# A change to a kernel

A Trainium2 kernel in raw Bass. Each change is traced through the code before it is run; then its result is given, and at the end why.

## The inputs

From the reference program:

~~~python
D_MODEL = 1024
BATCH = 1
SEQ = 1024
DEPTH = 2
N_META = 16
H_A = 4
QK_NOPE = 128
QK_ROPE = 64
V_DIM = 128
Q_LORA = 256
KV_LORA = 128
ROPE_THETA = 10000.0
Q_BLOCK = 128
H_B = 8
N_B = 64
RW = H_B * N_B
DECAY_LORA = 64
AAA_LORA = 64
GATE_LORA = 128
VRES_LORA = 32
RWKV_GN_EPS = 64e-5
MIX = H_A * V_DIM + RW
MLA_COLS = Q_LORA + KV_LORA + QK_ROPE
RWKV_COLS = 3 * RW + 2 * DECAY_LORA + 2 * AAA_LORA + GATE_LORA
IN_COLS = MLA_COLS + RWKV_COLS
N_GROUPS = 4
EXPERTS_PER_GROUP = 8
N_EXPERTS = N_GROUPS * EXPERTS_PER_GROUP
TOP_K = 2
E_HID = 256
MOE_BLOCK = 128
DN_ALPHA = (2 * DEPTH) ** 0.25
DN_BETA = (8 * DEPTH) ** -0.25
LN_EPS = 1e-5
RMS_EPS = 1e-6
DEPTH_2 = 1
CHUNK = 64
ATT_WIDTH = D_MODEL // 2
N_DIFF_HEADS = 4
DIFF_HEAD_DIM = ATT_WIDTH // (2 * N_DIFF_HEADS)
GMLP_WIDTH = D_MODEL - ATT_WIDTH
N_GMLP_GROUPS = 4
GMLP_GROUP_DIM = GMLP_WIDTH // N_GMLP_GROUPS
GMLP_CHUNK = 128
IN_WIDTH = 3 * ATT_WIDTH + 2 * GMLP_WIDTH
D_FF = 2816
CONV_WIDTH = 3
def setup_inputs(seed=0):
    out = dict(first_inputs(seed))
    for name, value in second_inputs(seed + 1).items():
        if name != "x":
            out[name + "_2"] = value
    return out
def setup_inputs(seed=0):
    import zlib
    import numpy as np
    out = dict(_drawn_inputs(seed))
    spreads = {}
    factors = {'mla_q_norm': 5.829,
     'mla_out_norm': 3.084,
     'rwkv_w2': 2.949,
     'rwkv_k_k': 6.218,
     'rwkv_k_a': 3.461,
     'rwkv_gn_g': 8.0,
     'rwkv_gn_b': 3.307,
     'moe_b_group': 8.0,
     'moe_b_expert': 8.0,
     'lambda_q1_2': 21.937,
     'lambda_k1_2': 28.874,
     'lambda_q2_2': 33.386}
    for name, (base, spread) in spreads.items():
        noise = np.random.default_rng([zlib.crc32(name.encode()), seed]).standard_normal(out[name].shape)
        drawn = base * np.exp(spread * noise) if base else spread * noise
        out[name] = __import__('jax').numpy.asarray(drawn.astype(out[name].dtype))
    for name, factor in factors.items():
        out[name] = (out[name] * factor).astype(out[name].dtype)
    return out
~~~

## The kernel

This version passes the check below. Parts that the changes do not touch are left out, as marked.

~~~python
import math
from contextlib import ExitStack
from itertools import groupby
import numpy as np
import concourse.bass as bass
from concourse import mybir
ALU = mybir.AluOpType
ACT = mybir.ActivationFunctionType
AX = mybir.AxisListType
F32 = mybir.dt.float32
I32 = mybir.dt.int32
F32R = mybir.dt.float32r
SB = 53000
DEPTH, D, SEQ, NMETA = 2, 1024, 1024, 16
L = SEQ + NMETA
C, NT = 104, 10
H, HP = 52, 116
# ... lines 18 to 61 left out
    for lv in range(6):
# ... lines 63 to 117 left out
        self.line, self.handle, self.step, self.value, self.final = line, line.handle, step, {}, False
    def tick(self, *event):
        self.line.n += self.step
        assert self.value.setdefault(event, self.line.n) == self.line.n, event
        return self.handle, self.step
# ... lines 123 to 154 left out
        self.base = (nc.sbuf_base + 31) // 32 * 32
# ... lines 156 to 159 left out
    def c(self, name, step=1):
# ... lines 161 to 199 left out
def mms(e, mats):
    for out, a, b, start, stop in mats:
        made = e.matmul(out, a, b, start=start, stop=stop)
    return made
# ... lines 204 to 215 left out
        self.P, self.n, self.key, self.x, self.gt, self.bt = P, n, key, x[0:n, :], gt[0:n, :], bt[0:n, :]
        self.dv, self.ac = counts
# ... lines 218 to 240 left out
    P.cr = P.region(CW, "consts")
    for n, (o, w) in COFF.items():
        P.K[n] = P.cr[:, o:o + w]
# ... lines 244 to 249 left out
    P.top = mark + 6 * L
    m.cos, m.sin = P.region(L, "cos"), P.region(L, "sin")
    P.top = mark + 9 * L
# ... lines 253 to 255 left out
    P.top = mark
def positions_sp(e, P):
    e.dma_start(P.pos.pi[0:64, :], rows(P.T["positions"][0], 64)).then_inc(*P.d("pos_in").tick(0))
def positions_store(e, P):
    m, T, out = P.pos, P.T, P.d("cossin_out")
    e.wait_ge(*P.c("pos_dve").at(0, "cos"))
    e.dma_start(T["cossin"][:, 0:L], m.cos[0:64, :]).then_inc(*out.tick(0, "cos"))
    e.wait_ge(*P.c("pos_act").at(0, "sin"))
    e.dma_start(T["cossin"][:, L:2 * L], m.sin[0:64, :]).then_inc(*out.tick(0, "sin"))
# ... lines 265 to 273 left out
def positions_dve(e, P, part):
    m, dv, ac = P.pos, P.c("pos_dve"), P.c("pos_act")
    n = 64
    pi, a, k, r, co = m.pi[0:n, :], m.ang[0:n, :], m.k[0:n, :], m.r[0:n, :], m.cos[0:n, :]
    if part == 0:
# ... lines 279 to 283 left out
        e.tensor_copy(a[:, NMETA:L], pi).then_inc(*dv.tick(0, "float"))
# ... lines 285 to 310 left out
    m, dv, ac = P.pos, P.c("pos_dve"), P.c("pos_act")
# ... lines 312 to 321 left out
    P.top = mark
# ... lines 323 to 360 left out
    m, dv, ac = P.emb, P.c("emb_dve"), P.c("emb_act")
# ... lines 362 to 395 left out
        for half in range(2):
# ... lines 397 to 475 left out
    P.top = first
    m.vf, m.v1, m.v0 = P.region2(4, 416, "vfirst"), P.region2(4, 32, "v1"), P.region(4, "v0")
    m.rn = [P.region2(NT, 2, "rnorm") for _ in range(2)]
    P.top = first + 2 * L
    m.sq, m.gate = P.region(L, "sq"), P.region(416, "gate")
    P.top = first + 2 * L + 1536
    m.v2, m.t32 = P.region(512, "v2"), P.region(416, "t32")
    P.top = mark
# ... lines 484 to 487 left out
    P.top = mark
# ... lines 489 to 507 left out
def front_sp(e, P, li):
    m, rw, T, into, pre = P.frt, P.rw, P.T, P.d("frt_in"), P.d("pre_in")
    x = small_numbers(li)
    def angles():
        if li == 0:
            positions_store(e, P)
        for o in range(2):
            part = slice(64 * o, 64 * o + 64)
            e.dma_start(m.cos[part, :], T["cossin"][:, 0:L]).then_inc(*P.d("frt_cs_in").tick(li, "cos", o))
            e.dma_start(m.sin[part, :], T["cossin"][:, L:2 * L]).then_inc(*P.d("frt_cs_in").tick(li, "sin", o))
# ... lines 518 to 534 left out
    for n, g, here in front_order(li):
# ... lines 536 to 543 left out
        for number, name in here:
            kind = name[0]
            if kind in ("turn pe", "turn q", "kn", "qn"):
                t0, tn = GROUPS[name[-1]]
                piece, _ = staged(turned_name(name))
# ... lines 549 to 558 left out
            elif kind == "v":
                i, piece = name[1], staged(name)[0]
                e.wait_ge(*P.c("frt_act").at(li, "small", number))
                e.dma_start(T["vm"][:, 512 * i:512 * i + 512], m.pair[piece][0:C].rearrange("p a t -> p (a t)")[:, 0:512]
                            ).then_inc(*P.d(f"frt_o{piece}_out").tick(li, name))
# ... lines 564 to 586 left out
def front_pe(e, P, li):
    m, rw, pe, dv, ac, prj = P.frt, P.rw, P.c("frt_pe"), P.c("frt_dve"), P.c("frt_act"), P.c("prj_pe")
# ... lines 589 to 599 left out
    for n, g, here in front_order(li):
# ... lines 601 to 606 left out
        mms(e, [y for k in range(8) for y in three(out, w.at(k), P.hT.at(k, slice(t0, t0 + tn)), k == 0, k == 7)]
            ).then_inc(*prj.tick(li, n, g))
        for number, name in here:
# ... lines 610 to 615 left out
            if kind == "sum q":
                e.wait_ge(*ac.at(li, "square", 1))
                mats = per_token(ps, [m.sums[0], m.sums[1]], 1, P.K["ones"][:, 0:1])
            elif kind == "sum kv":
                e.wait_ge(*ac.at(li, "square", 2))
                mats = per_token(ps, [m.sums[2]], 1, P.K["ones"][:, 0:1])
            elif kind in ("scale q", "scale kv"):
                which = kind == "scale kv"
                e.wait_ge(*dv.at(li, "rms", which))
                mats = spread(ps, [(slice(0, 128), m.rt[which])], name[1])
            elif kind == "turn pe":
                e.wait_ge(*P.c("prj_act").at(li, "out", BLOCK["pe", 0], name[1]))
                mats = [(ps[0:64, 0:tn], P.K["rot2"][0:64, 0:64], P.kpe[0:64, cs], True, True)]
            elif kind == "kn":
# ... lines 630 to 632 left out
                mats = [(ps[:, 0:tn], m.wkv[:, 256 * name[1]:256 * name[1] + 128], P.ckv[:, cs], True, True)]
            elif kind in ("qp", "qn"):
# ... lines 635 to 638 left out
                mats = [(ps[:, 0:tn], m.wuq[:, j, c0:c0 + 128], P.cq[:, j, cs], j == 0, j == 1) for j in range(2)]
            elif kind == "turn q":
                e.wait_ge(*ac.at(li, "small", x["qp", name[1], name[2]]))
                mats = [(ps[:, 0:tn], P.K["rot2"], m.out[staged(turned_name(name))[0]].x[:, 0, 0:tn], True, True)]
            elif kind == "v":
                i = name[1]
                mats = [(ps[0:C, :].rearrange("p (h e) -> p h e", h=4), P.ckv[:, C * i:C * i + C], wv, True, True)]
            elif kind == "low":
# ... lines 647 to 649 left out
                mats = [(ps[0:32, 0:tn], m.v1[:, j, :], rw.v[:, j, cs], j == 0, j == 3) for j in range(4)]
            elif kind == "gate":
                tn, j = GROUPS[name[1]][1], name[2]
                e.wait_ge(*ac.at(li, "small", x["low", name[1]]))
                mats = [(ps[:, 0:tn], m.v2[0:32, 128 * j:128 * j + 128], m.t32[0:32, 0:tn], True, True)]
            elif kind == "sum k":
                e.wait_ge(*ac.at(li, "square k", name[1]))
                mats = per_token(ps, [m.sq], 2, P.K["blk"][:, 0:128:64])
            else:
                j = name[1]
                e.wait_ge(*dv.at(li, "rnorm", j))
                mats = spread(ps, [(slice(64 * o, 64 * o + 64), m.rn[j % 2][:, :, o]) for o in range(2)], name[2])
            mms(e, mats).then_inc(*pe.tick(li, "small", number))
def front_act(e, P, li):
    m, rw, pe, dv, ac, prj = P.frt, P.rw, P.c("frt_pe"), P.c("frt_dve"), P.c("frt_act"), P.c("prj_act")
# ... lines 665 to 675 left out
    for n, g, here in front_order(li):
# ... lines 677 to 692 left out
        if kind == "u" and g == 2:
# ... lines 694 to 696 left out
            if j == 0:
                for piece in range(4):
                    e.wait_ge(*P.d(f"frt_o{piece}_out").end(li))
            e.activation(P.u[:, j, :], m.pt[n % 2][:, 1:L + 1], ACT.Copy, scale=m.mu[:, 2, j:j + 1]).then_inc(
# ... lines 701 to 723 left out
        for number, name in earlier:
            if name[0] in ("turn pe", "turn q"):
                t0, tn = GROUPS[name[-1]]
                piece, before = staged(turned_name(name))
                part = slice(0, 64 if name[0] == "turn pe" else 128)
                src = P.kpe[part, t0:t0 + tn] if name[0] == "turn pe" else m.out[piece].x[part, 0, 0:tn]
                e.wait_ge(*dv.at(li, "turned", number))
                e.activation(m.out[piece].hi[part, 0, 0:tn], src, ACT.Copy).then_inc(*ac.tick(li, "hi", number))
        earlier = here
        for number, name in here:
# ... lines 734 to 737 left out
            if kind in ("kn", "qp", "qn", "v"):
                piece, before = staged(name)
                if before:
                    e.wait_ge(*P.d(f"frt_o{piece}_out").at(li, before))
            if kind in ("kn", "qn"):
                tn = GROUPS[name[2]][1]
                e.activation(m.out[piece].hi[:, 0, 0:tn], ps[:, 0:tn], ACT.Copy).then_inc(*ac.tick(li, "hi", number))
            elif kind == "qp":
                tn = GROUPS[name[2]][1]
                e.activation(m.out[piece].x[:, 0, 0:tn], ps[:, 0:tn], ACT.Copy).then_inc(*ac.tick(li, "small", number))
            elif kind == "v":
                e.activation(m.pair[piece][0:C].rearrange("p a t -> p (a t)")[:, 0:512], ps[0:C, :], ACT.Copy).then_inc(
# ... lines 750 to 772 left out
def front_dve(e, P, li):
    m, rw, pe, dv, ac, prj = P.frt, P.rw, P.c("frt_pe"), P.c("frt_dve"), P.c("frt_act"), P.c("prj_dve")
# ... lines 775 to 779 left out
    for b in range(2):
        e.memset(m.pt[b][:, 0:1], 0.0).then_inc(*dv.tick(li, "left", b))
        e.memset(m.pt[b][:, L + 1:L + 2], 0.0).then_inc(*dv.tick(li, "right", b))
    e.memset(rw.rk8, 0.0).then_inc(*dv.tick(li, "zero"))
    def shifted(n, which):
# ... lines 785 to 788 left out
        if which == 0:
            e.wait_ge(*ac.at(li, "mid", n))
            e.scalar_tensor_tensor(o, p[:, 0:L], m.mu[:, 0, j:j + 1], o, ALU.mult, ALU.add).then_inc(
                *dv.tick(li, "prev", n))
        else:
            e.wait_ge(*dv.at(li, "prev", n))
            e.scalar_tensor_tensor(o, p[:, 2:L + 2], m.mu[:, 1, j:j + 1], o, ALU.mult, ALU.add).then_inc(
                *dv.tick(li, "next", n))
    earlier, turned = [], None
    for n, g, here in front_order(li):
# ... lines 799 to 812 left out
        for number, name in earlier:
            if name[0] in ("turn pe", "turn q"):
                t0, tn = GROUPS[name[-1]]
                to = m.out[staged(turned_name(name))[0]]
                part = slice(0, 64 if name[0] == "turn pe" else 128)
                src = P.kpe[part, t0:t0 + tn] if name[0] == "turn pe" else to.x[part, 0, 0:tn]
                e.wait_ge(*ac.at(li, "hi", number))
                e.tensor_tensor(to.lo[part, 0, 0:tn], src, to.hf[part, 0, 0:tn], ALU.subtract).then_inc(
                    *dv.tick(li, "rest", number))
        earlier = here
        for number, name in here:
# ... lines 824 to 839 left out
                e.tensor_tensor(vf, vf, v, ALU.subtract).then_inc(*dv.tick(li, "dv", g_, j))
# ... lines 841 to 857 left out
            elif kind in ("kn", "qn"):
                to = m.out[staged(name)[0]]
                e.wait_ge(*ac.at(li, "hi", number))
                e.tensor_tensor(to.lo[:, 0, 0:tn], ps[:, 0:tn], to.hf[:, 0, 0:tn], ALU.subtract).then_inc(
# ... lines 862 to 891 left out
MASKS = {14: 0, 15: 1, 16: 2, 18: 3, 20: 4, 22: 5}
BY_ACT = {2, 7, 8, 9} | {11 + 3 * lv for lv in range(5)} | {25 + 4 * x + n for x in range(2) for n in (0, 1, 3)}
ODD = [(slice(64 * o, 64 * o + 64), slice(64 * o, 64 * o + H)) for o in range(2)]
def scan_mem(P):
    rw = P.rw
    P.top = rw.saved
    P.scan = []
    for d in range(2):
# ... lines 900 to 905 left out
        last, P.top = P.top, first
        m.T1, m.TT, m.XX = P.region2(8, H, "T"), P.region2(8, H, "TT"), P.region2(8, H, "XX")
        m.rh = P.region(416, "rh")[:, 0:256]
        m.LM = [P.region2(8, H, "lm") for _ in range(2)]
# ... lines 910 to 912 left out
        m.ak, m.ab = P.region3(8, 2, H, "Ak"), P.region3(8, 2, H, "Ab")
# ... lines 914 to 917 left out
        m.qmask = bc(P.K["qf" if d == 0 else "qb"][0:HP, :].unsqueeze(1), [HP, 4, 2 * H])
        m.lmask = P.K["mf" if d == 0 else "mb"]
        P.scan.append(m)
def rounds():
    for n in range(STEPS * NT + STAGGER):
        turns_ = []
        for d in range(2):
            step, ph = divmod(n - STAGGER * d, STEPS)
# ... lines 926 to 928 left out
        for k, (_, d, step, phases) in enumerate(turns_):
# ... lines 930 to 938 left out
def half(d, step, ch):
    t0 = chunk(d, step).start + H * ch
    return slice(t0, t0 + H)
def by_chunk(x):
    return x.rearrange("p j (c t) -> p j c t", c=2)
def scan_bank(P, d, step, use):
    return P.ps[2 * d + (USES * step + use) % 2]
def scan_free(e, P, li, d, step, use):
    step, use = divmod(USES * step + use - 2, USES)
    if step >= 0:
        e.wait_ge(*P.c("scan_act" if use in BY_ACT else "scan_dve").at(li, d, step, "ev", use))
def squares(ps):
    return ps[:, 0:8 * H].rearrange("p (u t) -> p u t", t=H)
def level_of(phase):
    return 1 + (phase - 16) // 2, phase % 2 == 1
def with_state(ps, m, S, ch, row, terms):
    mats = []
    for j in range(4):
        jc, hs = slice(64 * j, 64 * j + 64), slice(H * ch, H * ch + H)
        for q, r in ODD:
            mats.append((ps[r, jc], m.kr[q, j, row, hs], S[q, j, :], True, False))
        for n, (x, y) in enumerate(terms):
            for q, r in ODD:
                mats.append((ps[r, jc], x[r, 4 * ch + j, row, :], y[r, jc], False, n == len(terms) - 1))
    return mats
def turns(e, P, pairs):
    made = []
# ... lines 966 to 968 left out
    return mms(e, made)
def scan_pe(e, P, li, d, step, ph):
    rw, pe, dv, ac, po = P.rw, P.c("scan_pe"), P.c("scan_dve"), P.c("scan_act"), P.c("scan_pool")
    m, sl, key = P.scan[d], chunk(d, step), (li, d, step)
    if ph == 0:
        out = [scan_bank(P, d, step, use)[:, 0:416].rearrange("p (j t) -> p j t", t=C) for use in range(2)]
        for use in range(2):
# ... lines 976 to 981 left out
    if ph == 3:
        scan_free(e, P, li, d, step, 2)
        b = scan_bank(P, d, step, 2)
        turns(e, P, [(b[r, 256 * ch + 64 * j:256 * ch + 64 * j + 64], rw.v[q, j, half(d, step, ch)])
                   for ch in range(2) for j in range(4) for q, r in ODD]).then_inc(*pe.tick(*key, 2))
    if 12 <= ph < 14:
        e.wait_ge(*dv.at(*key, "kr1" if ph == 12 else "hb0"))
        mat = 1 if ph == 12 else 0
        for ch in range(2):
            use = 2 * ph - 21 + ch
            b, hs = scan_bank(P, d, step, use), slice(H * ch, H * ch + H)
            scan_free(e, P, li, d, step, use)
            mms(e, [(b[r, 2 * H * j:2 * H * j + 2 * H].rearrange("p (a t) -> p a t", a=2),
                     m.hb[q, mat, j, hs], m.kr[q, j, :, hs], True, True) for j in range(4) for q, r in ODD]
                ).then_inc(*pe.tick(*key, use))
    if ph == 14:
        for k in range(2):
            b = scan_bank(P, d, step, 7 + k)
            scan_free(e, P, li, d, step, 7 + k)
            turns(e, P, [(b[r, 256 * ch + 64 * j:256 * ch + 64 * j + 64], m.hb[q, k, j, H * ch:H * ch + H])
                       for ch in range(2) for j in range(4) for q, r in ODD]).then_inc(*pe.tick(*key, 7 + k))
        scan_free(e, P, li, d, step, 9)
        e.wait_ge(*po.at(*key, "rka"))
        mms(e, [(scan_bank(P, d, step, 9)[32 * d:32 * d + 8, 0:C], rw.rk8[:, j, :], m.aa[:, j, :], j == 0, j == 3)
                for j in range(4)]).then_inc(*pe.tick(*key, 9))
    if ph == 15:
        scan_free(e, P, li, d, step, 10)
        e.wait_ge(*po.at(*key, "lm", 0))
        b = squares(scan_bank(P, d, step, 10))
        turns(e, P, [(b[r, u, :], m.LM[0][r, u, :]) for u in range(8) for q, r in ODD]).then_inc(*pe.tick(*key, 10))
    if 16 <= ph < 26:
        lv, second = level_of(ph)
        base = 8 + 3 * lv
        if not second:
            b = squares(scan_bank(P, d, step, base))
            scan_free(e, P, li, d, step, base)
            e.wait_ge(*po.at(*key, "lm", lv))
            e.wait_ge(*dv.at(*key, "T", lv - 1))
            mms(e, [(b[r, u, :], m.LM[lv % 2][r, u, :], m.T1[r, u, :], True, True) for u in range(8) for q, r in ODD]
                ).then_inc(*pe.tick(*key, base))
        else:
            e.wait_ge(*ac.at(*key, "ev", base))
            if lv < 5:
                b = squares(scan_bank(P, d, step, base + 1))
                scan_free(e, P, li, d, step, base + 1)
                mms(e, [(b[r, u, :], m.TT[r, u, :], m.XX[r, u, :], True, True) for u in range(8) for q, r in ODD]
                    ).then_inc(*pe.tick(*key, base + 1))
            use = base + 2 if lv < 5 else base + 1
            b = squares(scan_bank(P, d, step, use))
            scan_free(e, P, li, d, step, use)
            mms(e, [(b[r, u, :], m.XX[r, u, :], m.TT[r, u, :], True, True) for u in range(8) for q, r in ODD]
                ).then_inc(*pe.tick(*key, use))
    if ph >= 26:
        x, part = divmod(ph - 26, 3)
        ch, S, use = m.chunks[x], m.S[x], 25 + 4 * x
        if part == 0:
            scan_free(e, P, li, d, step, use)
            e.wait_ge(*(dv.at(*key, "fS", x) if step or x else dv.at(li, d, "S0")))
            if x == 0:
                e.wait_ge(*ac.at(*key, "ev", 2))
                e.wait_ge(*dv.at(*key, "ev", 6))
            mms(e, with_state(scan_bank(P, d, step, use), m, S, ch, 0, [(m.ak, m.vt[:, ch, :])])).then_inc(
                *pe.tick(*key, use))
        if part == 1:
            b = scan_bank(P, d, step, use + 1)
            scan_free(e, P, li, d, step, use + 1)
            if x == 0:
                e.wait_ge(*dv.at(*key, "T", 5))
            e.wait_ge(*ac.at(*key, "ev", use))
            mms(e, [(b[r, 64 * j:64 * j + 64], m.TT[r, 4 * ch + j, :], m.rh[r, 64 * j:64 * j + 64], True, True)
                    for j in range(4) for q, r in ODD]).then_inc(*pe.tick(*key, use + 1))
        if part == 2:
            b = scan_bank(P, d, step, use + 2)
            mats = []
            for j in range(4):
                jc = slice(64 * j, 64 * j + 64)
                mats += [(b[q, jc], m.tm[r, 0, ch, jc], m.vt[r, ch, jc], True, False) for q, r in ODD]
                mats += [(b[q, jc], m.tm[r, 1, ch, jc], m.uu[r, jc], False, True) for q, r in ODD]
            scan_free(e, P, li, d, step, use + 2)
            e.wait_ge(*ac.at(*key, "ev", use + 1))
            mms(e, mats).then_inc(*pe.tick(*key, use + 2))
            scan_free(e, P, li, d, step, use + 3)
            mms(e, with_state(scan_bank(P, d, step, use + 3), m, S, ch, 1, [(m.ak, m.vt[:, ch, :]), (m.ab, m.uu)])
                ).then_inc(*pe.tick(*key, use + 3))
def scan_act(e, P, li, d, step, ph):
    rw, pe, dv, ac = P.rw, P.c("scan_pe"), P.c("scan_dve"), P.c("scan_act")
    m, sl, key = P.scan[d], chunk(d, step), (li, d, step)
    def take(out, view, use):
        e.wait_ge(*pe.at(*key, use))
        e.activation(out, view, ACT.Copy).then_inc(*ac.tick(*key, "ev", use))
    if ph == 1:
        e.wait_ge(*dv.at(*key, "ev", 0))
        e.activation(m.sig, m.sig, ACT.Tanh, scale=0.5).then_inc(*ac.tick(*key, "sig"))
        e.wait_ge(*dv.at(*key, "ev", 1))
        e.activation(m.aa, m.aa, ACT.Tanh, scale=0.5).then_inc(*ac.tick(*key, "aa"))
    if ph == 5:
        take(m.vt[0:HP].rearrange("p c n -> p (c n)"), scan_bank(P, d, step, 2)[0:HP, :], 2)
# ... lines 1079 to 1082 left out
        e.activation(m.eK, m.x1 if d == 0 else m.cs, ACT.Exp, scale=-KAPPA if d == 0 else KAPPA).then_inc(
            *ac.tick(*key, "eK"))
    if ph == 8:
        e.activation(m.ea, m.cs if d == 0 else m.x1, ACT.Exp, scale=-KAPPA).then_inc(*ac.tick(*key, "ea"))
    if ph == 9:
        e.wait_ge(*dv.at(*key, "f"))
        e.activation(m.f, m.f, ACT.Exp, scale=-0.5 * KAPPA).then_inc(*ac.tick(*key, "f"))
    if ph == 14:
        for k in range(2):
            take(m.tm[0:HP, k, :, :].rearrange("p c n -> p (c n)"), scan_bank(P, d, step, 7 + k)[0:HP, :], 7 + k)
        take(rw.bon[d][:, sl], scan_bank(P, d, step, 9)[32 * d:32 * d + 8, 0:C], 9)
    if 16 <= ph < 26 and not level_of(ph)[1]:
        use = 8 + 3 * level_of(ph)[0]
        take(m.XX[0:HP], squares(scan_bank(P, d, step, use))[0:HP], use)
    if ph >= 26:
        x, part = divmod(ph - 26, 3)
        use = 25 + 4 * x
        if part == 0:
            take(m.rh[0:HP, :], scan_bank(P, d, step, use)[0:HP, 0:256], use)
        if part == 1:
            take(m.uu[0:HP, :], scan_bank(P, d, step, use + 1)[0:HP, 0:256], use + 1)
        if part == 2:
            if step and x == 0:
                e.wait_ge(*P.d(f"scan_y{d}_out").at(li, step - 1, 3))
            take(m.ys[0:HP, m.chunks[x], :], scan_bank(P, d, step, use + 3)[0:HP, 0:256], use + 3)
def scan_dve(e, P, li, d, step, ph):
    rw, pe, dv, ac, po = P.rw, P.c("scan_pe"), P.c("scan_dve"), P.c("scan_act"), P.c("scan_pool")
    ident = bc(P.K["id52"][0:HP, :].unsqueeze(1), [HP, 8, H])
    m, sl, key = P.scan[d], chunk(d, step), (li, d, step)
    if ph == 1:
        for use, dst, row in ((0, m.sig, 2 + d), (1, m.aa, 4 + d)):
            src = scan_bank(P, d, step, use)[:, 0:416].rearrange("p (j t) -> p j t", t=C)
            e.wait_ge(*pe.at(*key, use))
            e.tensor_tensor(dst, src, bc(rw.par[:, row, :].unsqueeze(2), [128, 4, C]), ALU.add).then_inc(
                *dv.tick(*key, "ev", use))
# ... lines 1118 to 1126 left out
    if ph == 4:
        c4 = by_chunk(m.cs)
        e.wait_ge(*dv.at(*key, "cs"))
        e.tensor_copy(m.tot, c4[:, :, :, H - 1]).then_inc(*dv.tick(*key, "tot"))
        e.wait_ge(*dv.at(*key, "tot"))
        e.scalar_tensor_tensor(m.cs.rearrange("p j (c t) -> p (j c) t", c=2),
                               bc(m.tot.rearrange("p j c -> p (j c)").unsqueeze(2), [128, 8, H]), -0.5,
# ... lines 1134 to 1155 left out
    if 12 <= ph < 14:
        dst = m.ab if ph == 12 else m.ak
        for ch in range(2):
            use = 2 * ph - 21 + ch
            e.wait_ge(*pe.at(*key, use))
            e.tensor_tensor(dst[0:HP, 4 * ch:4 * ch + 4, :, :].rearrange("p j a t -> p j (a t)"),
                            scan_bank(P, d, step, use)[0:HP, 0:416].rearrange("p (j x) -> p j x", j=4),
                            m.qmask, ALU.mult).then_inc(*dv.tick(*key, "ev", use))
    if ph == 15:
        e.wait_ge(*po.at(*key, "lm", 0))
        e.tensor_tensor(m.TT[0:HP], m.LM[0][0:HP], ident, ALU.add).then_inc(*dv.tick(*key, "TT0"))
        e.wait_ge(*pe.at(*key, 10))
        e.tensor_tensor(m.T1[0:HP], squares(scan_bank(P, d, step, 10))[0:HP], ident, ALU.add).then_inc(
            *dv.tick(*key, "ev", 10))
        dv.also(*key, "T", 0)
    if 16 <= ph < 26 and level_of(ph)[1]:
        lv = level_of(ph)[0]
        base = 8 + 3 * lv
        if lv < 5:
            e.wait_ge(*pe.at(*key, base + 1))
            e.tensor_tensor(m.T1[0:HP], m.T1[0:HP], squares(scan_bank(P, d, step, base + 1))[0:HP], ALU.add
                            ).then_inc(*dv.tick(*key, "ev", base + 1))
        use = base + 2 if lv < 5 else base + 1
        e.wait_ge(*pe.at(*key, use))
        e.tensor_tensor(m.TT[0:HP], m.TT[0:HP], squares(scan_bank(P, d, step, use))[0:HP], ALU.add
                        ).then_inc(*dv.tick(*key, "ev", use))
        dv.also(*key, "T", lv)
    def shrink(x):
        e.tensor_tensor(m.S[x], m.S[x], bc(m.f[:, x, :].unsqueeze(2), [128, 4, 64]), ALU.mult).then_inc(
            *dv.tick(*key, "fS", x))
    if ph == 24 and step:
        e.wait_ge(*ac.at(*key, "f"))
        e.wait_ge(*dv.at(li, d, step - 1, "S", 1))
        shrink(0)
    if ph in (28, 31):
        x = int(ph == 31)
        use = 27 + 4 * x
        e.wait_ge(*pe.at(*key, use))
        e.tensor_tensor(m.S[1 - x], m.S[x], scan_bank(P, d, step, use)[:, 0:256].rearrange("p (j n) -> p j n", j=4),
                        ALU.add).then_inc(*dv.tick(*key, "ev", use))
# ... lines 1196 to 1200 left out
def scan_pool(e, P, li, d, step, ph):
    rw, pe, dv, ac, po = P.rw, P.c("scan_pe"), P.c("scan_dve"), P.c("scan_act"), P.c("scan_pool")
    m, sl, key = P.scan[d], chunk(d, step), (li, d, step)
# ... lines 1204 to 1223 left out
    if ph in MASKS:
        lv = MASKS[ph]
        if lv == 0:
            e.wait_ge(*dv.at(*key, "ev", 4))
        elif lv == 2:
            e.wait_ge(*dv.at(*key, "T", 0))
        elif lv > 2:
            e.wait_ge(*pe.at(*key, 8 + 3 * (lv - 2)))
        e.tensor_tensor(m.LM[lv % 2][0:HP], m.ab[0:HP, :, 0, :],
                        bc(m.lmask[0:HP, H * lv:H * lv + H].unsqueeze(1), [HP, 8, H]), ALU.mult).then_inc(
            *po.tick(*key, "lm", lv))
def scan_sp(e, P, li, d, step, ph):
    if ph == 31:
        e.wait_ge(*P.c("scan_act").at(li, d, step, "ev", 32))
        y = P.T[f"y{d}"][chunk(d, step), :].rearrange("(c t) (j o n) -> t o c j n", c=2, o=2, n=64)
        for o in range(2):
            for ch in range(2):
                e.dma_start(y[:, o, ch], P.scan[d].ys[64 * o:64 * o + H, ch, :].rearrange("p (j n) -> p j n", j=4)
# ... lines 1242 to 1244 left out
def att_mem(P):
    m = P.att = Box()
    m.kn, m.kn_in = zip(*(P.pair(L, "kn") for _ in range(2)))
    m.vt = [P.region2(NT, 128, "v") for _ in range(2)]
    m.kpe = P.region(L, "kpe")
    m.qn, m.qn_in = zip(*(P.pair(C, "qn") for _ in range(2)))
    m.qp, m.ql = ([P.region(C, n) for _ in range(2)] for n in ("qp", "qp_lo"))
    m.p, m.pT = P.region(L, "p"), P.region2(NT, C, "pT")
# ... lines 1253 to 1255 left out
    P.top = P.rw.mark
def att_turn(n):
    made = []
    for k in range(6):
        q, at = divmod(n - k, STEPS)
# ... lines 1261 to 1275 left out
def att_sp(e, P, li, n):
    m, T = P.att, P.T
    for k, item in att_turn(n):
        h, i = divmod(item, NT)
# ... lines 1280 to 1288 left out
def att_pe(e, P, li, n):
    m, pe, dv, ac = P.att, P.c("att_pe"), P.c("att_dve"), P.c("att_act")
    kpe = m.kpe.bitcast(F32R)
    for k, item in att_turn(n):
        h, i = divmod(item, NT)
# ... lines 1294 to 1300 left out
        if k < 2:
            for g, (t0, tn) in list(enumerate(GROUPS))[2 * k:2 * k + 2]:
# ... lines 1303 to 1305 left out
                mms(e, three(out, m.qn[s].at(0), m.kn[h % 2].at(0, ts), True, False)
# ... lines 1307 to 1316 left out
        if k == 4:
# ... lines 1318 to 1323 left out
            mms(e, [(P.ps[7][0:C, 0:128], m.pT[0:C, j, :], m.vt[h % 2][0:C, j, :], j == 0, j == NT - 1)
                    for j in range(NT)]).then_inc(*pe.tick(li, "o", item))
def att_act(e, P, li, n):
    m, pe, dv, ac = P.att, P.c("att_pe"), P.c("att_dve"), P.c("att_act")
    for k, item in att_turn(n):
        h, i = divmod(item, NT)
# ... lines 1330 to 1348 left out
    m, pe, dv, ac = P.att, P.c("att_pe"), P.c("att_dve"), P.c("att_act")
# ... lines 1350 to 1389 left out
    for n, part in rounds():
# ... lines 1391 to 1395 left out
    for n, part in rounds():
# ... lines 1397 to 1402 left out
        for _, part in parts:
# ... lines 1404 to 1407 left out
    dv = P.c("scan_dve")
# ... lines 1409 to 1411 left out
    for n, part in rounds():
# ... lines 1413 to 1417 left out
    for n, part in rounds():
# ... lines 1419 to 1423 left out
def close_mem(P):
    rw = P.rw
    P.top = rw.mark - 15 * L
    P.gates = P.region2(2, NT, "gates")
    P.slots = P.region(NBLK, "slots").bitcast(I32)
    P.toks = P.region(NBLK, "toks").bitcast(I32)
    P.widx = P.region(NOVER, "widx").bitcast(I32)
    P.after_router = P.top
# ... lines 1432 to 1435 left out
    assert P.top <= rw.mark - 7 * L
    P.top = rw.mark
# ... lines 1438 to 1440 left out
    assert P.top <= rw.mark + 4 * L
    P.top = rw.saved
# ... lines 1443 to 1499 left out
def close_pe(e, P, li):
    rw, m, pe, dv, ac = P.rw, P.clo, P.c("clo_pe"), P.c("clo_dve"), P.c("clo_act")
    def product(i, c):
# ... lines 1503 to 1508 left out
        mms(e, [x for k in range(8) for x in three(P.ps[4 + c][0:C, :], m.mT[i % 2].at(k),
# ... lines 1510 to 1562 left out
    m, pe, dv, ac = P.clo, P.c("clo_pe"), P.c("clo_dve"), P.c("clo_act")
# ... lines 1564 to 1607 left out
    m, dv, ac, po = P.clo, P.c("clo_dve"), P.c("clo_act"), P.c("clo_pool")
# ... lines 1609 to 1623 left out
    m, pe, dv, ac, po = P.clo, P.c("clo_pe"), P.c("clo_dve"), P.c("clo_act"), P.c("clo_pool")
# ... lines 1625 to 1718 left out
    P.top = P.after_router + NT * 36 + 36
# ... lines 1720 to 1734 left out
    P.top = mark
# ... lines 1736 to 1738 left out
    m, dv, ac = P.rt, P.c("rt_dve"), P.c("rt_act")
# ... lines 1740 to 1749 left out
def route_pe(e, P, li):
    m, dv, pe = P.rt, P.c("rt_dve"), P.c("rt_pe")
# ... lines 1752 to 1754 left out
    mms(e, [(pr, P.K["tri"][0:n, :], m.OO.rearrange("p i e -> p (i e)"), True, False),
            (pr, P.K["ones"][0:n, 0:n], m.run.rearrange("p i e -> p (i e)"), False, True)]).then_inc(*pe.tick(li, "rank"))
    e.matmul(P.ps[1][:, 0:32], P.K["ones"][0:n, :], m.tot[0:n, :], start=True, stop=True).then_inc(*pe.tick(li, "count"))
    for piece in range(4):
        e.wait_ge(*dv.at(li, "at", piece))
        mms(e, [(P.ps[2][:, 0:NBLK], m.atplace[:, j, :], m.inblock[:, j, :], j == 0, j == 2 * NT - 1)
                for j in range(5 * piece, 5 * piece + 5)]).then_inc(*pe.tick(li, "slots", piece))
def route_dve(e, P, li):
    m, dv, ac, pe = P.rt, P.c("rt_dve"), P.c("rt_act"), P.c("rt_pe")
# ... lines 1764 to 1851 left out
    for piece in range(4):
        js = slice(5 * piece, 5 * piece + 5)
        e.wait_ge(*dv.at(li, "in"))
        e.tensor_tensor(m.atplace[:, js, :], across(m.place[:, js], 128), count(5, 128), ALU.is_equal).then_inc(
            *dv.tick(li, "at", piece))
# ... lines 1857 to 1869 left out
    P.top = P.after_router
# ... lines 1871 to 1902 left out
def moe_pool(e, P, li):
# ... lines 1904 to 1910 left out
    def gather(out, table, idx, bound, sem, *event):
        e.indirect_dma_start(out, None, table, bass.IndirectOffsetOnAxis(idx, 0), bounds_check=bound, oob_is_err=False
                             ).then_inc(*P.d(sem).tick(li, *event))
    def rows_in(b):
        if b >= NX:
            e.wait_ge(*pe.at(li, "xT", b - NX, 1))
        gather(m.xb[b % NX], T["h"], P.toks[:, table_column(b):table_column(b) + 1], L - 1, f"moe_x{b % NX}_in", b)
# ... lines 1918 to 1927 left out
            if b >= NB:
                e.wait_ge(*pe.at(li, "down", b - NB, 1))
            gather(m.w2[s].x[:, 0, :], v2, P.widx[:, o:o + 1], wb, f"moe_w2{s}_in", b)
    for b in range(NX - 1):
        rows_in(b)
    for b in range(NBLK + 2):
        if b + NB - 1 < NBLK:
            load(b + NB - 1)
        if b + NX - 1 < NBLK:
            rows_in(b + NX - 1)
        if b >= 2:
            e.wait_ge(*ac.at(li, "yo", b - 2, 1))
            e.indirect_dma_start(T["ys"], bass.IndirectOffsetOnAxis(P.slots[:, table_column(b - 2):table_column(b - 2) + 1], 0), m.yo[b % 2], None,
                                 bounds_check=2 * L - 1, oob_is_err=False).then_inc(
                *P.d(f"moe_y{b % 2}_out").tick(li, b - 2))
        if b and b + 1 < NBLK:
            load2(b + 1)
        if b < NBLK:
            w, c = m.w2[b % NB], slice(0, 1024)
            e.wait_ge(*ac.at(li, "w2", b))
            e.tensor_tensor(w.lo[:, 0, c], w.x[:, 0, c], w.hf[:, 0, c], ALU.subtract).then_inc(*po.tick(li, "w2", b))
def moe_weights_act(e, P, li, b):
    m, s = P.moe, b % NB
    for k in range(2):
        w = m.w13[s].at(k)
        e.wait_ge(*P.d(f"moe_w{1 + 2 * k}{s}_in").at(li, b))
        e.activation(w.hi, w.x, ACT.Copy).then_inc(*P.c("moe_act").tick(li, "w13", b, k))
def moe_act(e, P, li):
    m, pe, dv, ac = P.moe, P.c("moe_pe"), P.c("moe_dve"), P.c("moe_act")
    def up_hi(b):
        o = b % 2
        for half in range(2):
# ... lines 1960 to 1992 left out
    m, pe, dv, ac = P.moe, P.c("moe_pe"), P.c("moe_dve"), P.c("moe_act")
    def up_lo(b):
        o = b % 2
        for half in range(2):
# ... lines 1997 to 2018 left out
def moe_pe(e, P, li):
    m, pe, dv, ac, po = P.moe, P.c("moe_pe"), P.c("moe_dve"), P.c("moe_act"), P.c("moe_pool")
# ... lines 2021 to 2023 left out
        for half in range(2):
# ... lines 2025 to 2029 left out
    for b in range(NBLK + 2):
        if b + 1 < NBLK:
            up(b + 1)
        if b < NBLK:
# ... lines 2034 to 2038 left out
            mms(e, [x for k in range(8) for x in three(out, m.xT[o].at(k), w.at(slice(0, 2), slice(256 * k, 256 * k + 256)),
                                                       k == 0, k == 7)]).then_inc(*pe.tick(li, "up", b))
        if b >= 2:
# ... lines 2042 to 2045 left out
            for c in range(2):
# ... lines 2047 to 2049 left out
                mms(e, [x for k in range(2) for x in three(P.ps[5 + c][:, :], m.aT[p % 2].at(k), w[k], k == 0, k == 1)]
# ... lines 2051 to 2061 left out
    P.top = P.after_router
# ... lines 2063 to 2118 left out
    m, dv, ac = P.com, P.c("com_dve"), P.c("com_act")
# ... lines 2120 to 2146 left out
        for half in range(2):
# ... lines 2148 to 2158 left out
    P.top = CW
    P.cat = P.region2(8, D, "cat")
    qk_at = P.top
    P.qk = P.region2(8, SEQ, "qk")
    P.vt2 = P.region2(8, 512, "v2")
    P.b2_base = P.top
    xT = P.split(8, SEQ, "xT")
    assert xT.hi is not None and P.b2_base == XT2_AT
    P.b2_low = P.top
    P.top = qk_at
    m.w = [P.split(8, 512, "wv")]
    P.top = P.b2_low
# ... lines 2171 to 2176 left out
    P.b2_top = P.top
# ... lines 2178 to 2208 left out
def values_act(e, P):
    m, pe, dv, ac = P.val, P.c("val_pe"), P.c("val_dve"), P.c("val_act")
# ... lines 2211 to 2217 left out
    for i in range(8):
        e.wait_ge(*pe.at(0, "mm", 0, i))
        e.activation(P.vt2[:, i, :], P.ps[3 * (i % 2)][:, :], ACT.Copy).then_inc(*ac.tick(0, "ev", 0, i))
    for i in range(8):
# ... lines 2222 to 2224 left out
        e.activation(m.z[i % 3], P.ps[3 * (i % 2) + 1][:, :], ACT.Gelu).then_inc(*ac.tick(0, "ev", 1, i))
# ... lines 2226 to 2234 left out
    for i in range(8):
        e.wait_ge(*pe.at(0, "mm", 2, i))
        e.wait_ge(*(dv.at(0, "u", i - 3) if i >= 3 else pe.at(0, "mix", 5 + i)))
        e.activation(m.z[(8 + i) % 3], P.ps[3 * (i % 2) + 2][:, :], ACT.Gelu).then_inc(*ac.tick(0, "ev", 2, i))
def values_dve(e, P):
    m, pe, dv, ac = P.val, P.c("val_pe"), P.c("val_dve"), P.c("val_act")
# ... lines 2241 to 2251 left out
    for i in range(8):
        z, z3, mean, vr = m.z[i % 3], groups4(m.z[i % 3]), m.st[i % 3][:, 0, :], m.st[i % 3][:, 1, :]
        e.wait_ge(*ac.at(0, "ev", 1, i))
# ... lines 2255 to 2275 left out
    for i in range(8):
        u = P.cat[:, i, 512:1024]
        e.wait_ge(*ac.at(0, "ev", 2, i))
        e.wait_ge(*dv.at(0, "gate", i))
        e.tensor_tensor(u, u, m.z[(8 + i) % 3], ALU.mult).then_inc(*dv.tick(0, "u", i))
def values_pe(e, P):
    m, pe, dv, ac = P.val, P.c("val_pe"), P.c("val_dve"), P.c("val_act")
    def product(n, i):
        out = P.ps[3 * (i % 2) + n][:, :]
        if i >= 2:
            e.wait_ge(*ac.at(0, "ev", n, i - 2))
# ... lines 2287 to 2291 left out
    def mix(i):
# ... lines 2293 to 2298 left out
        mms(e, [(pg[:, g, :], m.wT[:, g, :], z3[:, g, :], True, True) for g in range(4)]).then_inc(*pe.tick(0, "mix", i))
# ... lines 2300 to 2317 left out
    P.top = P.b2_low
# ... lines 2319 to 2337 left out
def keys_act(e, P):
    m, pe, dv, ac = P.key, P.c("key_pe"), P.c("key_dve"), P.c("key_act")
    diff_lambda_act(e, P)
    for b, (n, c) in enumerate(HALVES):
# ... lines 2342 to 2344 left out
        e.activation(P.qk[:, n, 512 * c:512 * c + 512], P.ps[b % 3][:, :], ACT.Copy).then_inc(*ac.tick(0, "ev", n, c))
# ... lines 2346 to 2349 left out
    m, pe, dv, ac = P.key, P.c("key_pe"), P.c("key_dve"), P.c("key_act")
# ... lines 2351 to 2360 left out
def keys_pe(e, P):
    m, pe, dv, ac = P.key, P.c("key_pe"), P.c("key_dve"), P.c("key_act")
    def turn(b):
# ... lines 2364 to 2366 left out
        e.wait_ge(*ac.at(0, "ev", n, c))
        e.matmul(P.ps[3 + b % 3][:, :], P.K["rot2"], P.qk[:, n, 512 * c:512 * c + 512], start=True, stop=True).then_inc(
            *pe.tick(0, "rot", n, c))
    for b, (n, c) in enumerate(HALVES):
        if c == 0:
            e.wait_ge(*P.c("key_pool").at(0, "lo", n))
        if b >= 3:
            e.wait_ge(*ac.at(0, "ev", *HALVES[b - 3]))
        mms(e, [x for k in range(8) for x in three(P.ps[b % 3][:, :], m.w[n % 3].at(k),
                                                   P.xT2.at(k, slice(512 * c, 512 * c + 512)), k == 0, k == 7)]
            ).then_inc(*pe.tick(0, "mm", n, c))
# ... lines 2378 to 2385 left out
    P.top = P.b2_top
    m.lq, m.lam, m.sub = P.region2(4, 64, "lq"), P.region(4, "lam"), P.region(128, "sub")
    P.top = P.b2_base
# ... lines 2389 to 2424 left out
def diff_pe(e, P):
    m, pe, dv, ac = P.dif, P.c("dif_pe"), P.c("dif_dve"), P.c("dif_act")
    before = {q: key for key, q in QUARTERS.items()}
    earlier = {q: key for key, q in SCORES.items()}
    for t in aged(len(ITEMS2), 3):
# ... lines 2430 to 2441 left out
        if n is not None:
            i, h = ITEMS2[n]
            for k, c, w in diff_chunks(i):
                mats, masks = [], []
# ... lines 2446 to 2455 left out
                mms(e, mats + masks).then_inc(*pe.tick(0, "s", n, k))
# ... lines 2457 to 2469 left out
    m, dv, ac = P.dif, P.c("dif_dve"), P.c("dif_act")
# ... lines 2471 to 2496 left out
    m, pe, dv, ac = P.dif, P.c("dif_pe"), P.c("dif_dve"), P.c("dif_act")
# ... lines 2498 to 2524 left out
    m, pe, dv, ac = P.dif, P.c("dif_pe"), P.c("dif_dve"), P.c("dif_act")
# ... lines 2526 to 2575 left out
    P.top = CW
    P.act2 = P.split(NF, 512, "act")
    P.x1T = [P.split(8, 512, "x1T") for _ in range(2)]
    P.ffn_base = P.top
    P.top = P.ffn_base - 16 * 512
    early = P.region(D, "h")
    P.top = P.ffn_base
# ... lines 2583 to 2588 left out
    P.top = CW + 8 * D
# ... lines 2590 to 2622 left out
        for n, before in BEFORE2.items():
# ... lines 2624 to 2628 left out
    m, pe, dv, ac = P.out2, P.c("out2_pe"), P.c("out2_dve"), P.c("out2_act")
# ... lines 2630 to 2655 left out
    m, pe, dv, ac = P.out2, P.c("out2_pe"), P.c("out2_dve"), P.c("out2_act")
# ... lines 2657 to 2696 left out
    m, pe, dv = P.out2, P.c("out2_pe"), P.c("out2_dve")
# ... lines 2698 to 3105 left out
def tensor_program(e, P):
# ... lines 3107 to 3122 left out
    e.wait_ge(*P.c("val_act").at(0, "ev", 2, 7))
# ... lines 3124 to 3173 left out
~~~

## The check

Each version is built for the chip and then run in the instruction-level simulator with its race detector on. The run must end, and the outputs must be finite and agree with the reference within bounds. A version can fail by a data race, a semaphore race, a deadlock, NaN or inf, wrong values, a read of memory that it has not written, or a refusal by the build. The simulator fills memory that was never written with NaN and refuses most reads of bytes that still belong to an earlier tile.

## Change 1, to the kernel above

~~~diff
--- before.py
+++ after.py
@@ -1938,7 +1938,7 @@
         if b >= 2:
             e.wait_ge(*ac.at(li, "yo", b - 2, 1))
             e.indirect_dma_start(T["ys"], bass.IndirectOffsetOnAxis(P.slots[:, table_column(b - 2):table_column(b - 2) + 1], 0), m.yo[b % 2], None,
-                                 bounds_check=2 * L - 1, oob_is_err=False).then_inc(
+                                 bounds_check=2 * L - 1, oob_is_err=False, compute_op=ALU.add).then_inc(
                 *P.d(f"moe_y{b % 2}_out").tick(li, b - 2))
         if b and b + 1 < NBLK:
             load2(b + 1)
~~~

### Trace

1. The diff has one hunk, in `moe_pool`. The scatter of expert results, `e.indirect_dma_start(T["ys"], ..., m.yo[b % 2], None, bounds_check=2 * L - 1, oob_is_err=False)`, gains `compute_op=ALU.add`. It touches DRAM tensor `T["ys"]`, source `m.yo[0..1]`, index columns of `P.slots`, and semaphores `moe_y0_out` and `moe_y1_out`. No shape, slot, bank or tick changes.

2. Legality: does the issuing engine allow an accumulate? The call is on the Pool stream; its neighbours are `e.tensor_tensor(w.lo...)` and the gathers on the same `e`. The Trainium skill, on DMA, ties per-element accumulate to the software path from GpSimd. Source in SBUF and destination in DRAM fit that path. A cast is not visible, and none is added. The builder's signature for `compute_op` is not printed, but an accumulating scatter is a form the skill describes. No refusal shows.

3. Semaphores: does the count change? `.then_inc(*P.d(f"moe_y{b % 2}_out").tick(li, b - 2))` is untouched. At b=2 it ticks `moe_y0_out` for block 0, at b=3 `moe_y1_out` for block 1, at b=NBLK+1 the one for block NBLK-1. Same increments, same waits; no deadlock or semaphore race comes from the hunk.

4. Source: `e.wait_ge(*ac.at(li, "yo", b - 2, 1))` precedes the scatter. At b=2 it waits for half 1 of block 0, so `m.yo[0]` is complete if the halves tick in order on the one ACT counter. The read of `yo` is what it was. Closed by that wait.

5. Destination: the operation used to only write rows of `ys`; now it reads each row, adds and writes back. Who wrote those rows first? Rows are numbered 0..2L-1, that is 0..2079, with L = 1040. TOP_K is 2, so there are 2·1040 = 2080 token-expert slots, exactly one row each. The plain scatter therefore fills the whole table by itself, and nothing needs to clear it beforehand. In the printed lines the only write to `T["ys"]` is this scatter; no memset or zero store to it appears. Names near it, `T[f"y{d}"]`, are the scan outputs, a different tensor.

6. First trip, li=0, b=2: block 0's real rows are scattered. Each such row of `ys` has no earlier write, so the add reads never-written DRAM. The check fills that with NaN, and NaN + yo = NaN lands in the row. Padding rows: could they matter? With `oob_is_err=False` an index above 2079 is dropped, so they do not initialise anything. A middle trip, for instance b=10, repeats the same for block 8's rows, and the last trip b=NBLK+1 for the last block.

7. Does the NaN reach a result? `ys` is the expert output table; its reader is in the combine part, whose lines are left out, but every token's two rows exist to be read there for the next layer's h. NaN in all 2080 rows is then what that reader meets. Finding: NaN on the way, on every schedule.

8. Race question: do two accumulates in flight meet? Block 0's on `moe_y0_out` and block 1's on `moe_y1_out` may overlap, with no wait between them in this loop. The skill warns that an accumulate beside another access of the same bytes loses writes, and that a repeated index inside one DMA keeps one addend. Here each slot is a unique token-choice row, so across blocks and within one block the bytes differ. The construction of `slots` is left out, but the 2L bound fits one row per choice. The rows stay disjoint, so the added read opens no new overlap between blocks.

9. Layer 1, li=1: even if the table had started as zeros, rows would still hold layer 0's values, since nothing printed clears them between layers, DEPTH being 2. The sum ys(0)+ys(1) would be finite but wrong. This is a second fault, met later, and it would come first only if the unprinted lines zeroed the table once.

10. Ranking: the accumulate onto unwritten DRAM at li=0, b=2 is met first and is certain on every schedule; the stale layer-0 sum follows. The read is an in-bounds DRAM read, and what is likely to show is the NaN fill itself. The forecast is failure through NaN, with wrong values as the runner-up should the table happen to start finite.

Verdict before the run: it produces NaN or inf (chance of passing: 3 in 100).

### Result

The version produced NaN or inf.

~~~text
NonfiniteError: t_ys has 212992 nan elements, 100%
~~~

## Trying a fix

Steps 5 and 6 found this fault, and step 9 a second one. The message's `t_ys` is the table `T["ys"]`; its 212992 elements are 208 rows of 1024, likely one combine read for C = 104 tokens, all NaN. A repair that keeps the accumulate can zero all 2080 rows in each layer, completed before the first accumulate.

~~~diff
--- before.py
+++ after.py
@@ -1929,4 +1929,9 @@
                 e.wait_ge(*pe.at(li, "down", b - NB, 1))
             gather(m.w2[s].x[:, 0, :], v2, P.widx[:, o:o + 1], wb, f"moe_w2{s}_in", b)
+    e.memset(m.xb[0], 0.0).then_inc(*po.tick(li, "zero"))
+    e.wait_ge(*po.at(li, "zero"))
+    for i in range(2 * NT):
+        e.dma_start(T["ys"][C * i:C * i + C, :], m.xb[0][0:C, :]).then_inc(*P.d("moe_x0_in").tick(li, "zero", i))
+    e.wait_ge(*P.d("moe_x0_in").at(li, "zero", 2 * NT - 1))
     for b in range(NX - 1):
         rows_in(b)
~~~

Twenty stores of 104 rows cover all 2080 rows, and Pool waits for their full count before any gather refills `m.xb[0]` or any scatter adds, so each row becomes 0 + yo in both layers. The risks are the left-out shapes of `m.xb[0]` and `T["ys"]`, the order after layer 0's combine reads, and the extra ticks on `moe_pool` and `moe_x0_in`. The first gather already needs `m.xb[0]` free here, so the patch will probably pass. Chance of passing: 77 in 100.

The patched version passed the check.

The pass confirms that zeroing 20 × 104 = 2080 rows before the first add gives correct sums in both layers; the patched version was not run on a chip. It cures the fault and keeps the accumulate. It gives up any overlap of the zero stores with the first gathers; a separate zero tile would let the wait stand before the first scatter. That `m.xb[0]` was free, and that layer 0's reads of `T["ys"]` had ended before layer 1's zero stores, rested on left-out waits.

## Why change 1 failed

The deciding rule is that an accumulating DMA reads its destination, which the Trainium skill on DMA states; the NaN fill is the check's own. Before the change the plain scatter overwrote each row and needed no cleared table.

A chip would be harmed too: the sum takes in whatever DRAM held, and layer 1 would add onto layer 0's rows unless an unseen line clears them (not run).

The trace in hindsight. The forecast was right. Step 5 decided it, by finding that nothing printed writes the table before the scatter, and step 6 carried it to NaN. The recount holds: 2 × 1040 = 2080 rows, and b=10 stores block 8.

Step 7 rested on the left-out combine lines. Step 2 left the builder's acceptance of `compute_op` open; the pass with the accumulate kept settles that. Step 8's unique rows depend on the left-out building of `slots`. The patched version gave correct values with the adds in place, which agrees with that step but does not test it alone.

The second fault of step 9, layer 0's values kept in the sum, is closed in the patched version because `moe_pool` zeroes the table for each `li`. A table zeroed only once was not run.

To carry over. When a DMA store gains an accumulate, find who initialises every destination row before the first add, and again before each reuse whose sum must start afresh; a table that was only ever overwritten needed no such writer and may have none.
